# A change to a kernel

A Trainium2 kernel in raw Bass for eight cores. Each change is traced through the code before it is run; then its result is given, and at the end why.

## The inputs

From the reference program:

~~~python
D_MODEL = 1024
BATCH = 8
SEQ = 4096
DEPTH = 2
EPS = 1e-6
N_BRANCH = 4
BRANCH_WIDTH = D_MODEL // 2
GRID_W = 64
FNET_GROUPS = 4
FNET_GROUP_DIM = BRANCH_WIDTH // FNET_GROUPS
NAT_HEADS = 8
NAT_HEAD_DIM = BRANCH_WIDTH // NAT_HEADS
WIN_ROWS = 8
WIN_COLS = 16
CONV_WIDTH = 31
CONV_PAD = CONV_WIDTH // 2
CHUNK = 128
SGU_GROUPS = 4
SGU_GROUP_DIM = BRANCH_WIDTH // SGU_GROUPS
W_ = BRANCH_WIDTH
IN_SPLITS = (W_, 4 * W_, 6 * W_, 8 * W_, 12 * W_)
IN_COLS = 12 * W_ + N_BRANCH * D_MODEL
def setup_inputs(seed: int = 0) -> dict:
    key = jax.random.key(seed)
    ks = jax.random.split(key, 16)
    f32 = jnp.float32
    L, D, W = DEPTH, D_MODEL, BRANCH_WIDTH
    return {
        "x": jax.random.normal(ks[0], (BATCH, SEQ, D), f32),
        "norm_g": 1.0 + 0.02 * jax.random.normal(ks[1], (L, D), f32),
        "w_in": jax.random.normal(ks[2], (L, D, IN_COLS), f32) * D ** -0.5,
        "nat_rpb": 0.02 * jax.random.normal(ks[3], (L, NAT_HEADS, 2 * WIN_ROWS - 1, 2 * WIN_COLS - 1), f32),
        "conv_w": jax.random.normal(ks[4], (L, CONV_WIDTH, W), f32) * CONV_WIDTH ** -0.5,
        "conv_b": 0.01 * jax.random.normal(ks[5], (L, W), f32),
        "conv_ln_g": 1.0 + 0.02 * jax.random.normal(ks[6], (L, W), f32),
        "conv_ln_b": 0.01 * jax.random.normal(ks[7], (L, W), f32),
        "sgu_ln_g": 1.0 + 0.02 * jax.random.normal(ks[8], (L, W), f32),
        "sgu_ln_b": 0.01 * jax.random.normal(ks[9], (L, W), f32),
        "sgu_w": jax.random.normal(ks[10], (L, SGU_GROUPS, CHUNK, CHUNK), f32) * CHUNK ** -0.5,
        "sgu_b": 1.0 + 0.02 * jax.random.normal(ks[11], (L, SGU_GROUPS, CHUNK), f32),
        "w_branch": jax.random.normal(ks[12], (L, N_BRANCH, W, D), f32) * W ** -0.5,
        "w_out": jax.random.normal(ks[13], (L, D, D), f32) * D ** -0.5,
        "final_g": 1.0 + 0.02 * jax.random.normal(ks[14], (D,), f32),
    }
~~~

## The kernel

This version passes the check below. Parts that the changes do not touch are left out, as marked.

~~~python
import contextlib
import numpy as np
import ml_dtypes
import concourse.bass as bass
import concourse.mybir as mybir
from concourse.bass_utils import run_bass_kernel_spmd
F32 = mybir.dt.float32
BF16 = mybir.dt.bfloat16
AF = mybir.ActivationFunctionType
ALU = mybir.AluOpType
NPBF = ml_dtypes.bfloat16
T = 4096
D = 1024
W = 512
L = 2
# ... lines 16 to 25 left out
    C, S = np.cos(phi) / 8.0, np.sin(phi) / 8.0
# ... lines 27 to 54 left out
        for at, r0, k_row0, nrow in ((0, 24, 20, 16), (512, 0, 0, 12), (896, 56, 52, 12)):
# ... lines 56 to 71 left out
    def tick(self, name, key, by=1):
        self.n[name] = self.n.get(name, 0) + by
        self.count[name, key] = self.n[name]
        return by
    def frees(self, name, key, bank_key, by=1):
# ... lines 77 to 79 left out
    def at(self, name, key):
        return 1 if self.first is None else self.first.count[name, key]
# ... lines 82 to 87 left out
def write(book):
# ... lines 89 to 92 left out
    ng_in = din("norm_g_bc", [L, 128, D])
    fg_in = din("final_g_bc", [128, D])
    win_in = din("w_in", [L, D, 10240])
    wbr_in = din("w_branch", [L, 4 * W, D])
    wout_in = din("w_out", [L, D, D])
# ... lines 98 to 120 left out
    thm_d = scratch("thm", [4 * D, T])
    ys_d = scratch("ys", [4 * W, T])
    x1_d = scratch("x1", [T, D], F32)
    stack = contextlib.ExitStack()
    NBF = 103 * 1024
# ... lines 126 to 130 left out
    class Arena:
        def __init__(self, base=0):
            self.off = base
        def bf(self, n):
            o = self.off
            self.off += (n + 31) // 32 * 32
            assert self.off <= NBF, self.off
            return SB[:, o:o + n]
        def f32(self, n):
            o = self.off
            self.off += (2 * n + 31) // 32 * 32
            assert self.off <= NBF, self.off
            return SBF[:, o // 2:o // 2 + n]
    A0 = Arena()
# ... lines 145 to 148 left out
    neghalf = A0.f32(4)
    eps_t = A0.f32(1)
# ... lines 151 to 162 stand in the diff
    AT0 = A1.off
# ... lines 164 to 175 stand in the diff
    vst = [A3.bf(512) for _ in range(4)]
    vsts_ = [A3.f32(6) for _ in range(4)]
# ... lines 178 to 180 left out
    SH3 = A3.off
    A2 = Arena(A3.off)
# ... lines 183 to 185 left out
    A5 = Arena(NBF - 22112)
# ... lines 187 to 223 left out
    gr = [A4.bf(1024) for _ in range(2)]
# ... lines 225 to 232 left out
    assert A4.off <= TOPW, A4.off
# ... lines 234 to 238 left out
    def key_groups(j):
        return range(max(2 * j - 1, 0), min(2 * j + 3, 16))
# ... lines 241 to 256 stand in the diff
            if name not in made:
                made[name] = stack.enter_context(nc.semaphore(name))
# ... lines 259 to 265 stand in the diff
        return slice(blk * 512, (blk + 1) * 512)
    CHUNKS = [("gateA", 8), ("gate", 10)]
    ORDER = [0, 4, 5, 6, 7, 8, 10, 11, 1, 2, 3, 9] + [12 + c for c in range(8)]
    POS = {idx: p for p, idx in enumerate(ORDER)}
    DST = {1: (qT_d, 0), 2: (kT_d, 0), 3: (vtok_d, 0), 4: (hc_d, 0), 6: (uT_d, 0), 7: (vn_d, 0), 8: (ys_d, 0),
           9: (gu_d, 0), 10: (gu_d, 512), 11: (gu_d, 1024)}
    DST.update({12 + c: (thm_d, 512 * c) for c in range(8)})
# ... lines 273 to 275 left out
    for n in range(160):
# ... lines 277 to 279 left out
        elif n % 4 != 3 and n % 8 != 5:
            FRONT.append("inputs")
    FRONT += ["inputs"] * (128 - FRONT.count("inputs"))
    MIX = []
    for n in range(160):
        MIX.append("proj")
        if n < 80 and n % 2 == 1:
            MIX.append("conv")
        elif n >= 92 and (n - 92) * 35 // 66 != (n - 91) * 35 // 66:
            MIX.append("gating")
# ... lines 290 to 298 stand in the diff
        n = STAGED.index(idx) * 4 + g - 2
# ... lines 300 to 304 left out
    with nc.Block() as block:
        @block.tensor
        def _(e):
# ... lines 308 to 324 left out
            def phase_end(p):
                e.drain().then_inc(S["phase_over"], 1)
                e.wait_ge(S["phase_over"], 5 * (p + 1))
            def zrows(l, idx, i):
# ... lines 329 to 332 left out
                ins.then_inc(S["projected"], tick("projected", (l, idx, 0, i)))
            def zgroup(l, idx, g, blk, of=4):
# ... lines 335 to 341 left out
                ins.then_inc(S["projected"], tick("projected", (l, idx, g, blk)))
            e.wait_ge(S["const_loaded"], 16 * 2)
            for l in range(L):
                P0 = l * PHASES
# ... lines 346 to 413 left out
                parts = {"inputs": inputs(), "fourier": fourier()}
# ... lines 415 to 479 left out
                parts = {"proj": proj(), "conv": conv(), "gating": gating()}
# ... lines 481 to 483 left out
                def logits():
                    for n in range(256):
                        idx = 12 + n // 32
                        if n % 32 == 0:
                            wn = "weights_loaded%d" % (POS[idx] % 2)
                            e.wait_ge(S[wn], at(wn, (l, idx)))
                        zgroup(l, idx, n % 32 // 8, n % 8, 4)
                        yield
                def attention():
                    for s in range(131):
                        if s < 128:
# ... lines 495 to 510 left out
                            part, at0 = table_part(j)
# ... lines 512 to 527 left out
                        if s >= 3:
# ... lines 529 to 543 left out
                            ins.then_inc(S["attended"], tick("attended", (l, u)))
                        yield
# ... lines 546 to 558 stand in the diff
                            for kd in range(8):
                                ins = e.matmul(PS[b], lhsT=mT[:, kd, tt * 128:(tt + 1) * 128],
                                               rhs=wo[:, kd, hf * 512:(hf + 1) * 512], start=(kd == 0), stop=(kd == 7))
                            ins.then_inc(S["out_projected"], tick("out_projected", (l, blk, tt, hf)))
                for blk in range(8):
                    ysb = ysbs[blk % 2]
                    e.wait_ge(S["ys_loaded%d" % (blk % 2)], at("ys_loaded%d" % (blk % 2), (l, blk, 1)))
                    for dg in range(8):
                        for n in range(4):
                            b = bank(("p", l, blk, dg, n))
                            for kc in range(4):
                                ins = e.matmul(PS[b], lhsT=wbr[:, n * 4 + kc, dg * 128:(dg + 1) * 128],
                                               rhs=ysb[:, n * 4 + kc, :], start=(kc == 0), stop=(kc == 3))
                            ins.then_inc(S["branch_projected"], tick("branch_projected", (l, blk, dg, n)))
# ... lines 573 to 579 stand in the diff
                e.drain().then_inc(S["phase_over"], 1)
                e.wait_ge(S["phase_over"], 5 * (p + 1))
            e.wait_ge(S["const_loaded"], 16 * 2)
            e.wait_ge(S["eps_set"], 1)
            for l in range(L):
                P0 = l * PHASES
# ... lines 586 to 595 left out
                for grp in range(8):
# ... lines 597 to 604 left out
                    for blk in stage1_blocks(grp):
                        for g in range(4):
                            if (g + blk) % 2 == 0:
                                e.wait_ge(S["projected"], at("projected", (l, 0, g, blk)))
# ... lines 609 to 612 left out
                def inputs():
                    for t in range(32):
# ... lines 615 to 618 left out
                        e.wait_ge(S["projected"], at("projected", key[1:]))
# ... lines 620 to 622 left out
                    for n in range(32):
                        g, blk = n // 8, n % 8
                        sb_ = stage_slot(6, g)
                        if blk == 0:
                            e.wait_ge(S["stage_stored%d" % sb_], at("stage_stored%d" % sb_, stage_prev(l, 6, g)))
                        if blk % 2 == 1:
                            key = ("z", l, 6, g, blk)
                            e.wait_ge(S["projected"], at("projected", key[1:]))
                            e.activation(out=stage[sb_][:, bs512(blk)], in_=PS[book.bank(key)], func=AF.Copy).then_inc(
# ... lines 632 to 650 left out
                parts = {"inputs": inputs(), "fourier": fourier()}
                for part in FRONT:
                    next(parts[part], None)
                for kind, idx in CHUNKS:
                    for n in range(32):
# ... lines 656 to 658 left out
                        e.wait_ge(S["projected"], at("projected", key[1:]))
# ... lines 660 to 662 left out
                def gate(idx, t0):
                    for n in range(32):
# ... lines 665 to 667 left out
                        e.wait_ge(S["projected"], at("projected", key[1:]))
# ... lines 669 to 671 left out
                def proj():
                    yield from gate(11, 96)
                    for idx in (1, 2):
                        for n in range(32):
                            g, blk = n // 8, n % 8
                            sb_ = stage_slot(idx, g)
                            if blk == 0:
                                e.wait_ge(S["stage_stored%d" % sb_], at("stage_stored%d" % sb_, stage_prev(l, idx, g)))
                            if blk % 2 == 1:
                                key = ("z", l, idx, g, blk)
                                e.wait_ge(S["projected"], at("projected", key[1:]))
# ... lines 683 to 688 left out
                    for i in range(32):
                        if i % 2 == 1:
                            v = i % 4
                            e.wait_ge(S["projected"], at("projected", (l, 3, 0, i)))
# ... lines 693 to 728 left out
                parts = {"proj": proj(), "conv": conv()}
# ... lines 730 to 733 left out
                def logits():
                    for n in range(256):
                        idx, g, blk = 12 + n // 32, n % 32 // 8, n % 8
                        sb_ = stage_slot(idx, g)
                        if blk == 0:
                            e.wait_ge(S["stage_stored%d" % sb_], at("stage_stored%d" % sb_, stage_prev(l, idx, g)))
                        key = ("z", l, idx, g, blk)
                        e.wait_ge(S["projected"], at("projected", key[1:]))
                        e.activation(out=stage[sb_][:, bs512(blk)], in_=PS[book.bank(key)], func=AF.Tanh, scale=0.5).then_inc(
                            S["stage_by_act"], frees("stage_by_act", key[1:], key))
                        yield
                def attention():
                    for s in range(131):
                        if s < 128:
                            hp, j, c = TILES[s]
                            nk = len(key_groups(j)) * 128
                            if s >= 3:
                                e.wait_ge(S["probs_turned"], at("probs_turned", (l, s - 3)))
                            if s >= 2:
                                e.wait_ge(S["sums_inverted"], at("sums_inverted", (l, s - 2)))
                            for h in range(2):
                                e.wait_ge(S["row_maximum"], at("row_maximum", (l, s, h)))
                                e.activation(out=Ps[s % 3][h][:, 0:nk], in_=PS[book.bank(("qk", l, s, h))][:, 0:nk], func=AF.Exp,
                                             bias=negmax[s % 2][:, h:h + 1], accum_out=sums[s % 2][:, h:h + 1]).then_inc(
                                    S["probs"], frees("probs", (l, s, h), ("qk", l, s, h)))
# ... lines 759 to 766 stand in the diff
                        e.wait_ge(S["branch_projected"], at("branch_projected", (l, blk - 2, 7, 3)))
                    for hf in range(2):
                        e.dma_start(out=ysbs[blk % 2][:, hf * 8:(hf + 1) * 8, :],
                                    in_=ys_d.ap()[hf * 1024:(hf + 1) * 1024, bs512(blk)].rearrange("(j p) t -> p j t", p=128)
                                    ).then_inc(S[ysn], tick(ysn, (l, blk, hf), 16))
                def outproj(blk):
                    for tt in range(4):
                        i = blk * 4 + tt
                        b2 = i % 2
                        if l == L - 1:
# ... lines 777 to 779 left out
                            e.activation(out=sq7s[b2], in_=xt7[i % 4], func=AF.Square).then_inc(
                                S["out_squared"], tick("out_squared", i))
                            e.wait_ge(S["out_normed"], at("out_normed", i))
                        else:
                            e.wait_ge(S["out_tile"], at("out_tile", (l, i, 1)))
# ... lines 785 to 798 stand in the diff
                e.drain().then_inc(S["phase_over"], 1)
                e.wait_ge(S["phase_over"], 5 * (p + 1))
# ... lines 801 to 803 left out
            for l in range(L):
                P0 = l * PHASES
                e.wait_ge(S["norm_gain_loaded"], 16 * (l + 1))
# ... lines 807 to 814 left out
                for grp in range(8):
# ... lines 816 to 822 left out
                    for blk in stage1_blocks(grp):
                        for g in range(4):
                            if (g + blk) % 2 == 1:
                                e.wait_ge(S["projected"], at("projected", (l, 0, g, blk)))
                                e.tensor_copy(out=aT[:, g, bs512(blk)], in_=PS[book.bank(("z", l, 0, g, blk))]).then_inc(
                                    S["a_by_dve"], frees("a_by_dve", (l, g, blk), ("z", l, 0, g, blk)))
                phase_end(P0)
                def inputs():
                    for t in range(32):
# ... lines 832 to 835 left out
                        if blk == 0 and prev:
                            e.wait_ge(S["stage_stored%d" % sb_], at("stage_stored%d" % sb_, prev))
                        key = ("z", l, 4, g, blk)
                        e.wait_ge(S["projected"], at("projected", key[1:]))
# ... lines 840 to 844 left out
                    for n in range(32):
                        g, blk = n // 8, n % 8
                        sb_ = stage_slot(6, g)
                        if blk == 0:
                            e.wait_ge(S["stage_stored%d" % sb_], at("stage_stored%d" % sb_, stage_prev(l, 6, g)))
                        if blk % 2 == 0:
                            key = ("z", l, 6, g, blk)
                            e.wait_ge(S["projected"], at("projected", key[1:]))
                            e.tensor_copy(out=stage[sb_][:, bs512(blk)], in_=PS[book.bank(key)]).then_inc(
                                S["stage_by_dve"], frees("stage_by_dve", key[1:], key))
                        yield
                    for i in range(33):
                        if i < 32:
                            v = i % 4
                            e.wait_ge(S["projected"], at("projected", (l, 7, 0, i)))
# ... lines 860 to 892 left out
                parts = {"inputs": inputs(), "fourier": fourier()}
# ... lines 894 to 1024 left out
                parts = {"proj": proj(), "conv": conv(), "gating": gating()}
# ... lines 1026 to 1028 left out
                def attention():
                    for s in range(131):
# ... lines 1031 to 1046 left out
                        if 2 <= s < 130:
# ... lines 1048 to 1050 left out
                            if u >= 2:
                                e.wait_ge(S["attended"], at("attended", (l, u - 2)))
# ... lines 1053 to 1055 left out
                        if s >= 3 and TILES[s - 3][2] == 3:
# ... lines 1057 to 1059 left out
                            e.wait_ge(S["attended"], at("attended", (l, s - 3)))
                            gv = gr[j // 2 % 2].rearrange("p (j r c w) -> p j c r w", j=2, r=8, c=4)[:, j % 2]
# ... lines 1062 to 1064 left out
                            ins.then_inc(S["attention_block"], frees("attention_block", (l, hp, j), ("y", l, hp, j)))
                        yield
                parts = {"attention": attention()}
# ... lines 1068 to 1075 stand in the diff
                        b2 = i % 2
                        xo = xt7[i % 4]
                        e.wait_ge(S["x7_loaded%d" % (i % 4)], at("x7_loaded%d" % (i % 4), (l, i)))
                        for hf in range(2):
                            key = ("o", l, blk, tt, hf)
                            hs = slice(hf * 512, (hf + 1) * 512)
                            e.wait_ge(S["out_projected"], at("out_projected", key[1:]))
                            e.scalar_tensor_tensor(out=xo[:, hs], in0=PS[book.bank(key)], scalar=0.25, in1=xo[:, hs],
                                                   op0=ALU.mult, op1=ALU.add).then_inc(
                                S["out_tile"], frees("out_tile", (l, i, hf), key))
                        if l == L - 1:
                            e.wait_ge(S["out_squared"], at("out_squared", i))
                            e.tensor_scalar(out=sq7s[b2], in0=sq7s[b2], scalar1=1.0 / D, scalar2=EPS, op0=ALU.mult, op1=ALU.add,
                                            accum_out=ms7s[b2]).then_inc(S["out_mean_square"], tick("out_mean_square", i))
                            e.wait_ge(S["out_rstd"], at("out_rstd", i))
                            e.scalar_tensor_tensor(out=xo, in0=xo, scalar=rs7s[b2], in1=fg_bc, op0=ALU.mult,
                                                   op1=ALU.mult).then_inc(S["out_normed"], tick("out_normed", i))
                pc = 0
                for blk in range(8):
                    mT = mTs[blk % 2]
                    tname = "thm_loaded%d" % (blk % 2)
# ... lines 1097 to 1102 stand in the diff
                            e.scalar_tensor_tensor(out=tn[n], in0=thms[blk % 2][:, n * 8 + dg, :], scalar=1.0,
                                                   in1=PS[book.bank(key)], op0=ALU.add, op1=ALU.mult).then_inc(
# ... lines 1105 to 1107 left out
                        e.tensor_tensor(out=tn[2], in0=tn[2], in1=tn[3], op=ALU.add).then_inc(
                            S["pair_sum"], tick("pair_sum", (l, blk, dg, 1)))
                        e.tensor_tensor(out=tn[0], in0=tn[0], in1=tn[1], op=ALU.add).then_inc(
                            S["pair_sum"], tick("pair_sum", (l, blk, dg, 0)))
                        if dg == 0 and blk >= 2:
                            e.wait_ge(S["out_projected"], at("out_projected", (l, blk - 2, 3, 1)))
                        e.wait_ge(S["pair_sum"], at("pair_sum", (l, blk, dg, 0)))
                        e.tensor_tensor(out=mT[:, dg, :], in0=tn[0], in1=tn[2], op=ALU.add).then_inc(
                            S["merged"], tick("merged", (l, blk, dg)))
# ... lines 1117 to 1123 stand in the diff
                e.drain().then_inc(S["phase_over"], 1)
                e.wait_ge(S["phase_over"], 5 * (p + 1))
            def load_w(l, idx):
                wn = "weights_loaded%d" % (POS[idx] % 2)
                if idx in (4, 5):
                    for half in range(2):
                        c0 = W_COLS[4 + half] + (idx - 4) * 256
                        e.dma_start(out=wbuf[POS[idx] % 2][:, :, half * 256:half * 256 + 256],
                                    in_=win_in.ap()[l][:, c0:c0 + 256].rearrange("(k p) c -> p k c", p=128)).then_inc(
                            S[wn], tick(wn, (l, idx), 16))
                    return
                e.dma_start(out=wbuf[POS[idx] % 2], in_=win_in.ap()[l][:, W_COLS[idx]:W_COLS[idx] + 512].rearrange(
                    "(k p) c -> p k c", p=128)).then_inc(S[wn], tick(wn, (l, idx), 16))
            def chunk_end(l, idx):
# ... lines 1138 to 1146 stand in the diff
                    if grp >= 2:
                        e.wait_ge(S["h_scaled"], at("h_scaled", (l, 4 * grp - 5)))
                    e.tensor_scalar(out=rstd[grp % 2], in0=ms[grp % 2], scalar1=1.0 / D, scalar2=EPS, op0=ALU.mult,
# ... lines 1150 to 1153 left out
                phase_end(P0)
                load_w(l, 5)
                e.wait_ge(S["projected"], at("projected", (l, 5, 1, 7)))
                load_w(l, 6)
                e.wait_ge(S["projected"], at("projected", (l, 5, 3, 7)))
                load_w(l, 7)
                e.wait_ge(S["projected"], at("projected", (l, 6, 3, 7)))
# ... lines 1161 to 1170 left out
                e.wait_ge(S["projected"], at("projected", chunk_end(l, 7)))
                load_w(l, 10)
                e.wait_ge(S["projected"], at("projected", chunk_end(l, 8)))
                load_w(l, 11)
                phase_end(P0 + 1)
                def proj():
                    for n in range(160):
                        if n % 32 == 1:
                            p = 8 + n // 32
                            e.wait_ge(S["projected"], at("projected", chunk_end(l, ORDER[p - 2])))
# ... lines 1181 to 1208 left out
                parts = {"proj": proj(), "conv": conv(), "gating": gating()}
# ... lines 1210 to 1217 left out
                def logits():
                    for n in range(256):
                        if n % 32 == 1 and n < 224:
                            p = 13 + n // 32
                            e.wait_ge(S["projected"], at("projected", chunk_end(l, ORDER[p - 2])))
                            load_w(l, ORDER[p])
                        if n == 80:
                            e.dma_start(out=wbr, in_=wbr_in.ap()[l].rearrange("(j p) d -> p j d", p=128)).then_inc(
                                S["merge_weights_loaded"], 16)
                        yield
                def attention():
                    for s in range(131):
                        if 1 <= s < 129:
                            u = s - 1
                            nk = len(key_groups(TILES[u][1])) * 128
                            e.wait_ge(S["sums_inverted"], at("sums_inverted", (l, u)))
                            for h in range(2):
                                e.tensor_scalar(out=Ps[u % 3][h][:, 0:nk], in0=Ps[u % 3][h][:, 0:nk], scalar1=recs[u % 2][:, h:h + 1],
                                                scalar2=None, op0=ALU.mult).then_inc(
                                    S["probs_normed"], tick("probs_normed", (l, u, h)))
                        if s < 128:
                            hp, j, c = TILES[s]
                            if c == 1 and (hp, j) != (0, 0):
                                if j == 1 and hp < 3:
                                    e.wait_ge(S["scores"], at("scores", (l, hp * 32 + 3, 1)))
                                    load_table(hp + 1, 1)
                                elif j == 7 and hp < 3:
                                    e.wait_ge(S["scores"], at("scores", (l, hp * 32 + 27, 1)))
                                    load_table(hp + 1, 0)
                                elif j == 0:
# ... lines 1248 to 1267 stand in the diff
                e.drain().then_inc(S["phase_over"], 1)
                e.wait_ge(S["phase_over"], 5 * (p + 1))
            def load_xn(l, i):
                xn = "x_loaded%d" % (i % 8)
                if i >= 8:
                    e.wait_ge(S["h_scaled"], at("h_scaled", (l, i - 8)))
                e.dma_start(out=xt[i % 8], in_=xsrc[l].ap()[i * 128:(i + 1) * 128, :]).then_inc(S[xn], tick(xn, (l, i), 16))
            for i in range(4):
                load_xn(0, i)
            for ap, src in ((ident, c_ident), (neghalf, c_neghalf)):
                e.dma_start(out=ap, in_=src.ap()).then_inc(S["const_loaded"], 16)
            e.dma_start(out=g_bc, in_=ng_in.ap()[0]).then_inc(S["norm_gain_loaded"], 16)
            for i in range(4, 8):
                load_xn(0, i)
# ... lines 1282 to 1284 left out
            for g in range(4):
                for c0, n in ((0, 16), (16 + T, 48)):
# ... lines 1287 to 1295 stand in the diff
                phase_end(P0)
# ... lines 1297 to 1305 left out
                for g in range(4):
                    e.wait_ge(S["tanh_used"], at("tanh_used", (l, 8 * g + 7)))
                    sn = "stage_stored%d" % stage_slot(4, g)
                    e.dma_start(out=hc_d.ap()[g * 128:(g + 1) * 128, 16:16 + T], in_=stage[stage_slot(4, g)]).then_inc(
                        S[sn], tick(sn, (l, 4, g), 16))
                for g in range(4):
                    e.wait_ge(S["stage_by_dve"], at("stage_by_dve", (l, 6, g, 6)))
                    e.wait_ge(S["stage_by_act"], at("stage_by_act", (l, 6, g, 7)))
                    sn = "stage_stored%d" % stage_slot(6, g)
                    e.dma_start(out=uT_d.ap()[g * 128:(g + 1) * 128, :], in_=stage[stage_slot(6, g)]).then_inc(
# ... lines 1316 to 1321 left out
                for kind, idx in CHUNKS:
                    dst, row0 = DST[idx]
                    if idx == 10:
                        for g in range(4):
                            sn = "stage_stored%d" % stage_slot(4, g)
                            e.wait_ge(S[sn], at(sn, (l, 4, g)))
# ... lines 1328 to 1333 left out
                    for g in range(4):
# ... lines 1335 to 1339 left out
                        sn = "stage_stored%d" % sb_
                        e.dma_start(out=dst.ap()[row0 + g * 128:row0 + (g + 1) * 128, :], in_=stage[sb_]).then_inc(
                            S[sn], tick(sn, (l, idx, g), 16))
                for g in (2, 3):
                    sn = "stage_stored%d" % stage_slot(10, g)
                    e.wait_ge(S[sn], at(sn, (l, 10, g)))
# ... lines 1346 to 1348 left out
                def proj():
                    for idx in (11, 1, 2, 3, 9):
                        dst, row0 = DST[idx]
                        for n in range(32):
# ... lines 1353 to 1361 left out
                            elif blk == 7:
# ... lines 1363 to 1367 left out
                                sn = "stage_stored%d" % stage_slot(idx, g)
                                e.dma_start(out=dst.ap()[row0 + g * 128:row0 + (g + 1) * 128, :], in_=stage[stage_slot(idx, g)]).then_inc(
                                    S[sn], tick(sn, (l, idx, g), 16))
                            yield
                def load_gate(blk):
                    q = blk % 2
                    gn, sn = "gate_c_loaded%d" % q, "conv_stored%d" % q
                    if blk >= 2:
                        e.wait_ge(S[sn], at(sn, (l, blk - 2)))
                    e.dma_start(out=gucs[q], in_=gu_d.ap()[W:2 * W, bs512(blk)].rearrange("(g c) t -> c g t", c=128)).then_inc(
                        S[gn], tick(gn, (l, blk), 16))
                def load_gating(blk):
                    q = blk % 2
                    vn_, un, sn = "vn_loaded%d" % q, "u_loaded%d" % q, "sgu_stored%d" % q
# ... lines 1382 to 1387 left out
                    e.dma_start(out=ub[q], in_=uT_d.ap()[:, bs512(blk)].rearrange("(g c) t -> c g t", c=128)).then_inc(
# ... lines 1389 to 1393 left out
                def conv():
                    for blk in range(10):
                        for s in range(4):
# ... lines 1397 to 1400 left out
                            if s == 2 and blk >= 2:
                                q = blk % 2
                                sn = "conv_stored%d" % q
# ... lines 1404 to 1414 left out
                def gating():
                    yield
                    for blk in range(9):
                        for g in range(4):
                            if g == 0 and blk >= 1:
                                sn = "sgu_stored%d" % ((blk - 1) % 2)
                                e.wait_ge(S["sgu_done"], at("sgu_done", (l, 3, blk - 1)))
                                e.dma_start(out=ys_d.ap()[3 * W:4 * W, bs512(blk - 1)].rearrange("(g c) t -> c g t", c=128),
                                            in_=gub[(blk - 1) % 2]).then_inc(S[sn], tick(sn, (l, blk - 1), 16))
# ... lines 1424 to 1426 left out
                parts = {"proj": proj(), "conv": conv(), "gating": gating()}
                for part in MIX:
                    next(parts[part], None)
                for blk in (6, 7):
                    sn = "conv_stored%d" % (blk % 2)
                    e.wait_ge(S[sn], at(sn, (l, blk)))
                    sn = "sgu_stored%d" % (blk % 2)
                    e.wait_ge(S[sn], at(sn, (l, blk)))
                for g in (2, 3):
                    sn = "stage_stored%d" % stage_slot(9, g)
                    e.wait_ge(S[sn], at(sn, (l, 9, g)))
# ... lines 1438 to 1444 left out
                def load_gate_b(hp, qd):
                    gn = "gate_b_loaded%d" % (qd % 2)
                    e.dma_start(out=gr[qd % 2], in_=gu_d.ap()[hp * 128:(hp + 1) * 128, qd * 1024:(qd + 1) * 1024]).then_inc(
# ... lines 1448 to 1461 left out
                def logits():
                    for n in range(256):
                        idx, g, blk = 12 + n // 32, n % 32 // 8, n % 8
                        if blk == 7:
                            dst, row0 = DST[idx]
                            e.wait_ge(S["stage_by_act"], at("stage_by_act", (l, idx, g, 7)))
                            sn = "stage_stored%d" % stage_slot(idx, g)
                            e.dma_start(out=dst.ap()[row0 + g * 128:row0 + (g + 1) * 128, :], in_=stage[stage_slot(idx, g)]).then_inc(
                                S[sn], tick(sn, (l, idx, g), 16))
                        yield
                def attention():
                    for s in range(131):
                        n, c = s // 4, s % 4
                        hp, j = n // 8, n % 8
                        if s == 1:
                            load_q(0, 1)
                            load_k(0, 2)
                        elif s == 3:
                            load_v(0, 2)
                        elif s == 5:
                            load_gate_b(0, 1)
                            load_k(0, 3)
                        elif s == 7:
                            load_v(0, 3)
                        if c == 0 and n >= 2 and n % 2 == 0 and n <= 28:
                            m = n // 2 + 1
                            e.wait_ge(S["scores"], at("scores", (l, s - 1, 1)))
                            load_q(m // 4, m % 4)
                        if c == 1 and n >= 3 and n % 2 == 1 and n // 2 + 1 < 16:
                            m = n // 2 + 1
                            an = "attention_stored%d" % (m % 2)
                            e.wait_ge(S[an], at(an, (l, (m - 2) // 4, (m - 2) % 4)))
                            load_gate_b(m // 4, m % 4)
                        if c == 0 and (j in (3, 5, 7) and hp < 3 or j == 0 and 1 <= hp <= 3):
                            e.wait_ge(S["scores"], at("scores", (l, s - 1, 1)))
                            if j:
                                load_k(hp + 1, (j - 3) // 2)
                            else:
                                load_k(hp, 3)
                        if c == 3 and (j in (3, 5, 7) and hp < 3 or j == 0 and 1 <= hp <= 3):
                            e.wait_ge(S["attended"], at("attended", (l, s - 4)))
                            if j:
                                load_v(hp + 1, (j - 3) // 2)
                            else:
                                load_v(hp, 3)
                        if c == 3 and n >= 2 and n % 2 == 0:
                            m = n // 2 - 1
                            an = "attention_stored%d" % (m % 2)
                            e.wait_ge(S["attention_block"], at("attention_block", (l, m // 4, 2 * (m % 4) + 1)))
                            e.dma_start(out=ys_d.ap()[W + m // 4 * 128:W + (m // 4 + 1) * 128, m % 4 * 1024:(m % 4 + 1) * 1024],
                                        in_=gr[m % 2]).then_inc(S[an], tick(an, (l, m // 4, m % 4), 16))
                        yield
                load_q(0, 0)
                for qd in range(2):
# ... lines 1516 to 1538 stand in the diff
                    if i >= 4:
                        e.wait_ge(S["out_stored%d" % b4], at("out_stored%d" % b4, (l, i - 4)))
                    e.dma_start(out=xt7[b4], in_=xsrc[l].ap()[i * 128:(i + 1) * 128, :]).then_inc(S[xn], tick(xn, (l, i), 16))
                for blk in range(8):
                    if blk > 0:
# ... lines 1544 to 1561 stand in the diff
    _, counted = write(Book())
    nc, _ = write(Book(counted))
# ... lines 1564 to 1600 left out
~~~

## The check

Each version is built for the chip and then run in the instruction-level simulator with its race detector on. The run must end, and the outputs must be finite and agree with the reference within bounds. A version can fail by a data race, a semaphore race, a deadlock, NaN or inf, wrong values, a read of memory that it has not written, or a refusal by the build. The simulator fills memory that was never written with NaN and refuses most reads of bytes that still belong to an earlier tile.

## Change 1, to the kernel above

~~~diff
--- before.py
+++ after.py
@@ -151,12 +151,8 @@
     dft = A0.bf(4096)
     dftv = dft.rearrange("p (a b) -> p a b", b=64)
     BASE = A0.off
-    TOP0 = NBF - (16 * D + 8 * D + 32 * 512)
     TOPW = NBF - 16 * D
-    _AT = Arena(TOP0)
-    thm0 = _AT.bf(32 * 512).rearrange("p (j t) -> p j t", j=32)
-    wo = _AT.bf(8 * D).rearrange("p (j d) -> p j d", j=8)
-    wbr = _AT.bf(16 * D).rearrange("p (j d) -> p j d", j=16)
+    wbr = Arena(TOPW).bf(16 * D).rearrange("p (j d) -> p j d", j=16)
     zeros = wbr[:, 15, D - 64:D]
     A1 = Arena(BASE)
     hT = A1.bf(8 * T).rearrange("p (k t) -> p k t", k=8)
@@ -164,12 +160,17 @@
     aT = A1.bf(4 * T).rearrange("p (g t) -> p g t", g=4)
     wbuf = [A1.bf(8 * 512).rearrange("p (k c) -> p k c", k=8) for _ in range(2)]
     SH = A1.off
+    THM0 = SH + 2 * T
+    A1 = Arena(THM0)
+    xt = [A1.f32(D) for _ in range(8)]
     g_bc = A1.f32(D)
-    xt = [A1.f32(D) for _ in range(8)]
+    assert A1.off <= TOPW
+    A1 = Arena(TOPW)
     sqj = [A1.bf(D) for _ in range(4)]
     hb = [A1.bf(D) for _ in range(8)]
     ms = [A1.f32(4) for _ in range(2)]
     rstd = [A1.f32(4) for _ in range(2)]
+    assert A1.off <= NBF - 64
     A3 = Arena(SH)
     stage = [A3.bf(T) for _ in range(2)]
     thb_ = [A3.bf(512) for _ in range(2)]
@@ -241,16 +242,24 @@
     def table_part(j):
         return (1, 512) if j == 0 else (2, 896) if j == 7 else (0, 0)
     A7 = Arena(BASE)
-    ysbs = [A7.bf(16 * 512).rearrange("p (j t) -> p j t", j=16) for _ in range(2)]
-    thms = [thm0, A7.bf(32 * 512).rearrange("p (j t) -> p j t", j=32)]
+    thm1 = A7.bf(32 * 512).rearrange("p (j t) -> p j t", j=32)
+    ysb1 = A7.bf(16 * 512).rearrange("p (j t) -> p j t", j=16)
     mTs = [A7.bf(8 * 512).rearrange("p (j t) -> p j t", j=8) for _ in range(2)]
+    assert A7.off <= AT0
+    A7 = Arena(AT0)
+    ysbs = [A7.bf(16 * 512).rearrange("p (j t) -> p j t", j=16), ysb1]
+    wo = A7.bf(8 * D).rearrange("p (j d) -> p j d", j=8)
+    sq7s = [A7.f32(D) for _ in range(2)]
     tns = [[A7.bf(512) for _ in range(4)] for _ in range(2)]
+    assert A7.off <= SH
     xt7 = [A7.f32(D) for _ in range(4)]
-    sq7s = [A7.f32(D) for _ in range(2)]
+    assert A7.off <= THM0
+    A7 = Arena(THM0)
+    thms = [A7.bf(32 * 512).rearrange("p (j t) -> p j t", j=32), thm1]
+    fg_bc = A7.f32(D)
     ms7s = [A7.f32(1) for _ in range(2)]
     rs7s = [A7.f32(1) for _ in range(2)]
-    fg_bc = A7.f32(D)
-    assert A7.off <= TOP0
+    assert A7.off <= TOPW
     made = {}
     class Sems:
         def __getitem__(self, name):
@@ -259,7 +268,7 @@
             return made[name]
     S = Sems()
     tick, frees, at = book.tick, book.frees, book.at
-    PHASES = 5
+    PHASES = 3
     xsrc = [x_in, x1_d]
     xdst = [x1_d, out_t]
     def bs512(blk):
@@ -290,9 +299,12 @@
     MIX2 = []
     for n in range(256):
         MIX2.append("logits")
-        if n >= 12 and (n - 12) * 128 // 240 != (n - 11) * 128 // 240:
+        if 12 <= n < 224 and (n - 12) * 128 // 212 != (n - 11) * 128 // 212:
             MIX2.append("attention")
-    MIX2 += ["attention"] * 3
+        if n in (224, 226, 228):
+            MIX2.append("attention")
+        if n in (229, 230, 233, 236):
+            MIX2.append("merge_loads")
     def stage_slot(idx, g):
         return (STAGED.index(idx) * 4 + g) % 2
     def stage_prev(l, idx, g):
@@ -546,13 +558,14 @@
                 turn[0] = 0
                 parts = {"logits": logits(), "attention": attention()}
                 for part in MIX2:
-                    next(parts[part], None)
-                phase_end(P0 + 3)
+                    if part in parts:
+                        next(parts[part], None)
                 turn[0] = 0
-                e.wait_ge(S["merge_weights_loaded"], 16 * 2 * (l + 1))
+                e.wait_ge(S["merge_weights_loaded"], 16 * (l + 1))
                 def outproj(blk):
                     mT = mTs[blk % 2]
                     e.wait_ge(S["merged"], at("merged", (l, blk, 7)))
+                    e.wait_ge(S["out_weights_loaded"], 16 * (l + 1))
                     for tt in range(4):
                         for hf in range(2):
                             b = bank(("o", l, blk, tt, hf))
@@ -573,7 +586,8 @@
                         if dg == 3 and blk > 0:
                             outproj(blk - 1)
                 outproj(7)
-                phase_end(P0 + 4)
+                if l == L - 1:
+                    phase_end(P0 + 3)
         @block.scalar
         def _(e):
             def phase_end(p):
@@ -759,8 +773,8 @@
                         yield
                 parts = {"logits": logits(), "attention": attention()}
                 for part in MIX2:
-                    next(parts[part], None)
-                phase_end(P0 + 3)
+                    if part in parts:
+                        next(parts[part], None)
                 def load_ys(blk):
                     ysn = "ys_loaded%d" % (blk % 2)
                     if blk >= 2:
@@ -785,14 +799,14 @@
                         on = "out_stored%d" % (i % 4)
                         e.dma_start(out=xdst[l].ap()[i * 128:(i + 1) * 128, :], in_=xt7[i % 4]).then_inc(
                             S[on], tick(on, (l, i), 16))
-                load_ys(0)
                 for blk in range(8):
                     if blk + 1 < 8:
                         load_ys(blk + 1)
                     if blk > 0:
                         outproj(blk - 1)
                 outproj(7)
-                phase_end(P0 + 4)
+                if l == L - 1:
+                    phase_end(P0 + 3)
         @block.vector
         def _(e):
             def phase_end(p):
@@ -1068,8 +1082,8 @@
                 for part in MIX2:
                     if part in parts:
                         next(parts[part], None)
-                phase_end(P0 + 3)
-                e.wait_ge(S["final_gain_loaded"], 16 * (l + 1))
+                if l == L - 1:
+                    e.wait_ge(S["final_gain_loaded"], 16)
                 def outproj(blk):
                     for tt in range(4):
                         i = blk * 4 + tt
@@ -1097,6 +1111,10 @@
                     e.wait_ge(S[tname], at(tname, (l, blk, 3)))
                     for dg in range(8):
                         tn = tns[dg % 2]
+                        if blk == 0 and dg == 4:
+                            e.wait_ge(S["thm_rest_loaded"], 16 * (l + 1))
+                        if blk == 0 and dg == 7:
+                            e.wait_ge(S["thm_last_loaded"], 16 * (l + 1))
                         for n in range(4):
                             key = ("p", l, blk, dg, n)
                             e.wait_ge(S["branch_projected"], at("branch_projected", key[1:]))
@@ -1117,7 +1135,8 @@
                         if dg == 3 and blk > 0:
                             outproj(blk - 1)
                 outproj(7)
-                phase_end(P0 + 4)
+                if l == L - 1:
+                    phase_end(P0 + 3)
         @block.gpsimd
         def _(e):
             def phase_end(p):
@@ -1138,9 +1157,9 @@
                 return (l, idx, 0, 31) if idx in (3, 7) else (l, idx, 3, 7)
             for l in range(L):
                 P0 = l * PHASES
-                load_w(l, 0)
-                load_w(l, 4)
                 if l == 0:
+                    load_w(l, 0)
+                    load_w(l, 4)
                     e.wait_ge(S["const_loaded"], 16 * 2)
                 for grp in range(8):
                     e.wait_ge(S["x_squared"], at("x_squared", (l, 4 * grp + 3)))
@@ -1248,20 +1267,33 @@
                                     e.wait_ge(S["scores"], at("scores", (l, hp * 32 - 1, 1)))
                                     load_table(hp, 2)
                         yield
+                def merge_loads():
+                    yield
+                    yield
+                    yield
+                    e.wait_ge(S["attended"], at("attended", (l, 127)))
+                    e.wait_ge(S["attention_stored0"], at("attention_stored0", (l, 3, 2)))
+                    e.wait_ge(S["attention_stored1"], at("attention_stored1", (l, 3, 3)))
+                    e.dma_start(out=wo, in_=wout_in.ap()[l].rearrange("(j p) d -> p j d", p=128)).then_inc(
+                        S["out_weights_loaded"], 16)
+                    yield
                 for part in (1, 0, 2):
                     load_table(0, part)
-                parts = {"logits": logits(), "attention": attention()}
+                parts = {"logits": logits(), "attention": attention(), "merge_loads": merge_loads()}
                 for part in MIX2:
                     next(parts[part], None)
-                phase_end(P0 + 3)
-                e.dma_start(out=wo, in_=wout_in.ap()[l].rearrange("(j p) d -> p j d", p=128)).then_inc(
-                    S["merge_weights_loaded"], 16)
+                if l < L - 1:
+                    e.wait_ge(S["projected"], at("projected", chunk_end(l, 19)))
+                    load_w(l + 1, 0)
+                    e.wait_ge(S["merged"], at("merged", (l, 7, 7)))
+                    load_w(l + 1, 4)
                 if l == L - 1:
                     for i in range(32):
                         e.wait_ge(S["out_mean_square"], at("out_mean_square", i))
                         e.tensor_tensor(out=rs7s[i % 2], in0=ms7s[i % 2], in1=neghalf[:, 0:1], op=ALU.pow).then_inc(
                             S["out_rstd"], tick("out_rstd", i))
-                phase_end(P0 + 4)
+                if l == L - 1:
+                    phase_end(P0 + 3)
         @block.sync
         def _(e):
             def phase_end(p):
@@ -1287,9 +1319,7 @@
                     e.dma_start(out=hc_d.ap()[g * 128:(g + 1) * 128, c0:c0 + n], in_=zeros[:, 0:n]).then_inc(S["pad_stored"], 16)
             for l in range(L):
                 P0 = l * PHASES
-                if l > 0:
-                    e.dma_start(out=g_bc, in_=ng_in.ap()[l]).then_inc(S["norm_gain_loaded"], 16)
-                for i in range(8 if l == 0 else 0, 32):
+                for i in range(8, 32):
                     load_xn(l, i)
                 if l == 0:
                     e.wait_ge(S["pad_stored"], 16 * 8)
@@ -1516,23 +1546,46 @@
                     load_k(0, qd)
                     load_v(0, qd)
                 load_gate_b(0, 0)
-                parts = {"logits": logits(), "attention": attention()}
+                def load_thm(blk, sem, key, j0, j1):
+                    e.dma_start(out=thms[blk % 2][:, j0:j1, :], in_=thm_d.ap()[j0 * 128:j1 * 128, bs512(blk)].rearrange(
+                        "(j p) t -> p j t", p=128)).then_inc(S[sem], tick(sem, key, 16))
+                def stage_wait(idx):
+                    for g in (2, 3):
+                        sn = "stage_stored%d" % stage_slot(idx, g)
+                        e.wait_ge(S[sn], at(sn, (l, idx, g)))
+                def merge_loads():
+                    e.wait_ge(S["attention_block"], at("attention_block", (l, 3, 7)))
+                    e.dma_start(out=ys_d.ap()[W + 384:W + 512, 3072:4096], in_=gr[1]).then_inc(
+                        S["attention_stored1"], tick("attention_stored1", (l, 3, 3), 16))
+                    if l == L - 1:
+                        e.dma_start(out=fg_bc, in_=fg_in.ap()).then_inc(S["final_gain_loaded"], 16)
+                    yield
+                    e.wait_ge(S["attended"], at("attended", (l, 127)))
+                    e.wait_ge(S["attention_stored0"], at("attention_stored0", (l, 3, 2)))
+                    e.wait_ge(S["attention_stored1"], at("attention_stored1", (l, 3, 3)))
+                    for hf in range(2):
+                        e.dma_start(out=ysbs[0][:, hf * 8:(hf + 1) * 8, :],
+                                    in_=ys_d.ap()[hf * 1024:(hf + 1) * 1024, 0:512].rearrange("(j p) t -> p j t", p=128)
+                                    ).then_inc(S["ys_loaded0"], tick("ys_loaded0", (l, 0, hf), 16))
+                    yield
+                    stage_wait(18)
+                    for n in range(3):
+                        load_thm(0, "thm_loaded0", (l, 0, n), 8 * n, 8 * n + 8)
+                    yield
+                    load_thm(0, "thm_loaded0", (l, 0, 3), 24, 28)
+                    yield
+                parts = {"logits": logits(), "attention": attention(), "merge_loads": merge_loads()}
                 for part in MIX2:
                     next(parts[part], None)
-                e.wait_ge(S["attention_block"], at("attention_block", (l, 3, 7)))
-                e.dma_start(out=ys_d.ap()[W + 384:W + 512, 3072:4096], in_=gr[1]).then_inc(
-                    S["attention_stored1"], tick("attention_stored1", (l, 3, 3), 16))
-                e.wait_ge(S["attention_stored0"], at("attention_stored0", (l, 3, 2)))
-                e.wait_ge(S["attention_stored1"], at("attention_stored1", (l, 3, 3)))
-                for g in (2, 3):
-                    sn = "stage_stored%d" % stage_slot(19, g)
-                    e.wait_ge(S[sn], at(sn, (l, 19, g)))
-                phase_end(P0 + 3)
-                for qt in range(4):
-                    e.dma_start(out=thms[0][:, qt * 8:(qt + 1) * 8, :],
-                                in_=thm_d.ap()[qt * 1024:(qt + 1) * 1024, 0:512].rearrange("(j p) t -> p j t", p=128)).then_inc(
-                        S["thm_loaded0"], tick("thm_loaded0", (l, 0, qt), 16))
-                e.dma_start(out=fg_bc, in_=fg_in.ap()).then_inc(S["final_gain_loaded"], 16)
+                sn = "stage_stored%d" % stage_slot(19, 2)
+                e.wait_ge(S[sn], at(sn, (l, 19, 2)))
+                sn = "stage_stored%d" % stage_slot(19, 1)
+                e.wait_ge(S[sn], at(sn, (l, 19, 1)))
+                load_thm(0, "thm_rest_loaded", (l, "rest"), 28, 31)
+                stage_wait(19)
+                load_thm(0, "thm_last_loaded", (l, "last"), 31, 32)
+                if l < L - 1:
+                    e.dma_start(out=g_bc, in_=ng_in.ap()[l + 1]).then_inc(S["norm_gain_loaded"], 16)
                 def load_x(i):
                     b4 = i % 4
                     xn = "x7_loaded%d" % b4
@@ -1544,18 +1597,20 @@
                         for tt in range(4):
                             load_x((blk - 1) * 4 + tt)
                     if blk + 1 < 8:
-                        tname = "thm_loaded%d" % ((blk + 1) % 2)
                         if blk >= 1:
                             e.wait_ge(S["merged"], at("merged", (l, blk - 1, 7)))
                         for qt in range(4):
-                            e.dma_start(out=thms[(blk + 1) % 2][:, qt * 8:(qt + 1) * 8, :],
-                                        in_=thm_d.ap()[qt * 1024:(qt + 1) * 1024, bs512(blk + 1)].rearrange(
-                                            "(j p) t -> p j t", p=128)).then_inc(S[tname], tick(tname, (l, blk + 1, qt), 16))
+                            load_thm(blk + 1, "thm_loaded%d" % ((blk + 1) % 2), (l, blk + 1, qt), 8 * qt, 8 * qt + 8)
+                    elif l < L - 1:
+                        e.wait_ge(S["merged"], at("merged", (l, 6, 7)))
+                        for i in range(8):
+                            load_xn(l + 1, i)
                 for tt in range(4):
                     load_x(28 + tt)
                 for i in range(28, 32):
                     e.wait_ge(S["out_stored%d" % (i % 4)], at("out_stored%d" % (i % 4), (l, i)))
-                phase_end(P0 + 4)
+                if l == L - 1:
+                    phase_end(P0 + 3)
     stack.close()
     return nc, book
 def build():
~~~

### Trace

1. Hunks in order.
- Arena: `wbr` stays at TOPW. `wo` and `thm0` leave the top. `xt` and `g_bc` go to THM0 = SH + 2T. `sqj`, `hb`, `ms`, `rstd` go to TOPW.
- A7: `thm1`, `ysb1`, `mTs` over `hT`; `ysbs[0]`, `wo` over `aT`; `sq7s`, `tns` over `wbuf`; `xt7` over `stage`; `thms[0]`, `fg_bc`, `ms7s`, `rs7s` from THM0.
- PHASES 5 to 3. MIX2 is rescheduled with four `merge_loads` entries.
- Tensor: phase ends go, the `merge_weights_loaded` count is halved, `out_weights_loaded` is new.
- Scalar: phase ends and `load_ys(0)` go.
- Vector: `final_gain_loaded` is waited on only in the last layer; `thm_rest_loaded` and `thm_last_loaded` are new.
- GpSimd: next layer's `load_w` moves into the merge; `wo` loads in `merge_loads`.
- Sync: `merge_loads` does the `fg_bc`, `ysbs[0]` and first `thm` loads; `g_bc` and x of layer l+1 are prefetched.

2. Does it fit? NBF = 105472 and TOPW = 89088, in 2-byte elements. `hT` 32768, `aT` 16384 and `wbuf` 8192 give SH = BASE + 57344 and THM0 = BASE + 65536. The last A7 assert covers 16384 + 2048 + 4·32 = 18560, so BASE + 84096 ≤ 89088, or BASE ≤ 4992. The old assert was BASE + 59520 ≤ 64512, also BASE ≤ 4992, and it passed. `xt` plus `g_bc` need BASE + 83968, which is less. The `hT` overlay totals 16384 + 8192 + 8192 = 32768, exactly AT0. `ysbs[0]` and `wo` fill `aT`, `sq7s` (4096) is `wbuf[0]`, `tns` (4096) is `wbuf[1]`, so the SH assert holds with equality, and `xt7` (8192) ends at THM0. In SBUF, `sqj` and `hb` end near TOPW + 12416, below `zeros` at NBF − 64.

3. MIX2 counts. 12 ≤ n < 224 yields 128 attention steps, plus n = 224, 226, 228: 131, matching `range(131)`. `merge_loads` is called at 229, 230, 233, 236. The sync generator yields four times. The GpSimd one passes three bare yields and loads `wo` on the fourth call. Counts agree.

4. Phase numbers. Layer 0 uses phases 0, 1, 2; layer 1 has P0 = 3 and uses 3 to 6. Each wait is 5·(p + 1), with five engines incrementing in each phase. The sequence has no gap.

5. Does `load_ys(1)`, no longer behind a phase end, read `ys_d` columns 512 to 1023 before the attention rows are stored? Sync waits on `attention_stored0` for (3,0) before `load_gate_b(3, 2)` at m = 14. The wait of DVE on that gate load is in an omitted line, but its attention block needs the data, and later `row_maximum` increments, which the scalar engine awaits before Exp, follow on the same queue. Later `load_ys(blk)` waits on `branch_projected` of blk − 2, which follows the sync waits on both last attention stores. This looks ordered, subject to the omitted line.

6. First `thm` loads. j = 0..23 are idx 12..17 and j = 24..27 idx 18, after `stage_wait(18)`. j = 28..30 are idx 19 g 0..2, after the waits on slot 0 for g 2 and slot 1 for g 1. j = 31 comes after `stage_wait(19)`. DVE reads `n * 8 + dg`: dg 0..3 reach j 27 at most, dg 4 first touches 28, dg 7 first touches 31. The two new waits stand before exactly those reads, with 16 per layer.

7. Prefetch for layer 1. `load_xn(1, 0..7)` writes `thms[0]` after `merged` (0,6,7), the last even block. Its source rows 0..7 of `x1_d` were stored: `load_x(24..27)` waited on `out_stored` for 20..23. `load_w(1, 0)` waits on the end of chunk 19; `load_w(1, 4)` overwrites `tns` only after `merged` (0,7,7). `hb` and `sqj` overwrite `wbr` only after DVE and scalar pass `outproj(7)`, hence after the PE reads. No overlap is left open here.

8. `ys_loaded0` now has two issuers. Scalar runs `S[ysn], tick(ysn, (l, blk, hf), 16)` for blk 2, 4, 6; sync runs `"ys_loaded0", tick("ys_loaded0", (l, 0, hf), 16)` for blk 0. What threshold does `at` return? `tick` does `self.n[name] = self.n.get(name, 0) + by` and stores that running total. It counts in the order in which the builder calls it, not in run order. Each engine's function traces both layers in full before another engine's function does.

9. By hand in printed order, scalar's function comes before sync's. Scalar: layer 0 blk 2 → 16, 32; blk 4 → 48, 64; blk 6 → 80, 96; layer 1 → 112 up to 192. Sync then: layer 0 blk 0 → 208, 224; layer 1 → 240, 256. PE in layer 0, blk 0 executes `e.wait_ge(S["ys_loaded0"], at("ys_loaded0", (l, blk, 1)))` with 224. At run time sync adds 32. The next increment is scalar's blk 2 load, behind `branch_projected` of (0,0,7,3), which PE gives only after that wait. The semaphore stays at 32 against 224.

10. Could another tracing order rescue it? With sync traced first, its keys take 32 (layer 0) and 64 (layer 1), and scalar's layer 0 blk 2 takes 96. At run time blk 0 and blk 2 of layer 0 give 64; PE waits for 96 at blk 2. Scalar's blk 4 load needs `branch_projected` of blk 2. It stops there too. The second build with `Book(counted)` reuses the same totals, since `at` returns `self.first.count[name, key]`. Before the change all `ys_loaded0` ticks came from scalar, so trace order equalled run order.

11. Other moved ticks: `thm_loaded0` and `attention_stored1` are ticked on sync, `weights_loaded` on GpSimd, `x_loaded` on sync; all keep one tracer. `thm_rest_loaded`, `thm_last_loaded` and `out_weights_loaded` use literal counts.

12. One open place: `fg_bc` is loaded straight after the store from `gr[1]`, before the attention-store waits. Whether `gr` lies at THM0 + 16384 depends on omitted A4 lines. It concerns layer 1 only.

13. Weighing: the `ys_loaded0` wait in layer 0's merge is certain on every schedule and comes before the `fg_bc` question of layer 1. PE is expected to wait for a count that cannot arrive; scalar, DVE, GpSimd and sync then stop behind it. The forecast is a deadlock, found by the build or by the simulator.

Verdict before the run: it deadlocks (chance of passing: 4 in 100).

### Result

The version deadlocked.

~~~text
DeadlockException: Deadlock detected!
simulate(): machine quiescent with 5 timeline(s) still parked — deadlock:
  Core 0: ACT waits for PE, PE waits for ACT.
  Core 0: ACT is stuck at I-31814 (EventSemaphore, just before kernel.py:783): branch_projected (Sem161) is 0 and must be >= 32. PE I-12790 (Matmult, kernel.py:583) would add 1, but comes 5 instructions after I-12785, where PE is stuck; 511 more instructions would add to it.
  Core 0: PE is stuck at I-12785 (EventSemaphore, just before kernel.py:583): ys_loaded0 (Sem160) is 32 and must be >= 224. ACT I-31815 (DMACopy, kernel.py:783) would add 16, but comes 1 instruction after I-31814, where ACT is stuck; 13 more instructions would add to it.
  Core 0: DVE is stuck at I-37876 (EventSemaphore, just before kernel.py:1121): branch_projected (Sem161) is 0 and must be >= 1. PE I-12790 (Matmult, kernel.py:583) would add 1, but comes 5 instructions after I-12785, where PE is stuck; 511 more instructions would add to it.
  Core 0: SP is stuck at I-45803 (EventSemaphore, just before kernel.py:1550): merged (Sem164) is 0 and must be >= 8. DVE I-37888 (TensorTensor, kernel.py:1133) would add 1, but comes 12 instructions after I-37876, where DVE is stuck; 127 more instructions would add to it.
  Core 0: PL is stuck at I-44062 (EventSemaphore, just before kernel.py:1150): merged (Sem164) is 0 and must be >= 64. DVE I-37888 (TensorTensor, kernel.py:1133) would add 1, but comes 12 instructions after I-37876, where DVE is stuck; 127 more instructions would add to it.
~~~

## Trying a fix

Steps 8 and 9 found this fault: PE is stuck on ys_loaded0 at 32 against 224, and ACT, DVE, SP and PL stop behind it. Block 0 needs its own semaphore, so that each total is ticked by one engine and the early load on sync stays.

~~~diff
--- before.py
+++ after.py
@@ -576,5 +576,6 @@
                 for blk in range(8):
                     ysb = ysbs[blk % 2]
-                    e.wait_ge(S["ys_loaded%d" % (blk % 2)], at("ys_loaded%d" % (blk % 2), (l, blk, 1)))
+                    ysn = "ys_loaded%d" % (blk % 2) if blk else "ys_first_loaded"
+                    e.wait_ge(S[ysn], at(ysn, (l, blk, 1)))
                     for dg in range(8):
                         for n in range(4):
@@ -1567,5 +1568,5 @@
                         e.dma_start(out=ysbs[0][:, hf * 8:(hf + 1) * 8, :],
                                     in_=ys_d.ap()[hf * 1024:(hf + 1) * 1024, 0:512].rearrange("(j p) t -> p j t", p=128)
-                                    ).then_inc(S["ys_loaded0"], tick("ys_loaded0", (l, 0, hf), 16))
+                                    ).then_inc(S["ys_first_loaded"], tick("ys_first_loaded", (l, 0, hf), 16))
                     yield
                     stage_wait(18)
~~~

Sync alone ticks ys_first_loaded, to 32 and 64; scalar alone ticks ys_loaded0, to 96 per layer, so traced and run order agree and PE passes. One more semaphore is used. The deadlock hid everything after layer 0's first merge block: the fg_bc load ahead of the attention-store waits may race if gr lies there, and prefetches over omitted buffers are untested. The fix itself is nearly certain; those places hold most of the risk. Chance of passing: 77 in 100.

The patched version passed the check.

The pass confirms that the deadlock is gone and that it hid no second fault the check finds; the patched version was not run on a chip. The patch cures the fault: each of the two semaphores is now ticked by one engine. It gives up no overlap and no part of the change, only one more semaphore. The two edits were run together. The forecast says that the deadlock hid everything after layer 0's first merge block; it hid that block too, since `branch_projected` is 0 in the message. The forecast's worry about `fg_bc` rested on left-out lines.

## Why change 1 failed

The rule that decides the case is in `tick`: one running total per semaphore name, in the order in which the builder traces the engines. Before the change `load_ys(0)` stood on the scalar engine, so a single issuer made trace order equal run order for `ys_loaded0`.

A chip would be harmed too: the threshold is in the code, and the increments that would reach it stand behind the wait itself. The Trainium skill's page on debugging hangs lists unsatisfiable semaphore waits as a cause.

The trace in hindsight. The forecast before the first run was right, and by the real cause. Steps 8 and 9 decided it, and the stop of the other four engines in step 13 is in the message too.

One step has a slip. Step 7 says "source rows 0..7 of `x1_d`"; `load_xn` reads `i * 128:(i + 1) * 128`, so these are tiles 0 to 7, rows 0 to 1023. The conclusion stands, since the waits on tiles 20 to 23 cover them.

Step 5 rests on an omitted DVE wait. Step 12's `fg_bc` question rests on omitted A4 lines. The patched version leaves the order of those loads and stores as it was, and its pass shows no race there in the simulator. The failing run never reached layer 1's `merge_loads`.

To carry over. When a load moves to another engine but keeps a semaphore whose thresholds come from a running count, recount that semaphore in the builder's tracing order and compare it with the order in which the increments occur at run time.
